# A change to a kernel

A Trainium2 kernel in raw Bass. Each change is traced through the code before it is run; then its result is given, and at the end why.

## The inputs

From the reference program:

~~~python
D_MODEL = 1024
BATCH = 1
SEQ = 256
DEPTH = 1
DEC_BATCH = 1
DEC_SEQ = 1024
PAST_LEN = 512
GRID_W = 64
HEAD_DIM = 128
N_HEADS = D_MODEL // HEAD_DIM
N_KV_HEADS = N_HEADS // 4
Q_BLOCK = 128
ROPE_THETA = 10000.0
ATTN_W = N_HEADS * HEAD_DIM
KV_W = N_KV_HEADS * HEAD_DIM
POOL_WINDOWS = (2, 4, 8, 16)
POOL_GROUPS = len(POOL_WINDOWS)
POOL_W = D_MODEL // 2
POOL_GC = POOL_W // POOL_GROUPS
IN_W = ATTN_W + 2 * KV_W + POOL_W + 2 * D_MODEL
N_EXP_GROUPS = 4
EXP_PER_GROUP = 4
N_EXPERTS = N_EXP_GROUPS * EXP_PER_GROUP
TOP_K = 2
D_EXPERT = 256
EPS = 1e-6
kernel_name = "hybrid_diffusion_prefix_gqa_pool_hiermoe_step"
_drawn_inputs = setup_inputs
def setup_inputs(seed: int = 0) -> dict:
    key = jax.random.key(seed)
    ks = jax.random.split(key, 26)
    f32 = jnp.float32
    nrm = lambda k, shape, s: jax.random.normal(k, shape, f32) * s
    return {
        'x_prompt': nrm(ks[0], (BATCH, SEQ, D_MODEL), 1.0),
        'x_sample': nrm(ks[1], (DEC_BATCH, DEC_SEQ, D_MODEL), 1.0),
        'cache_k': nrm(ks[2], (DEC_BATCH, DEPTH, PAST_LEN, N_KV_HEADS, HEAD_DIM), 1.0),
        'cache_v': nrm(ks[3], (DEC_BATCH, DEPTH, PAST_LEN, N_KV_HEADS, HEAD_DIM), 1.0),
        'c': nrm(ks[4], (DEC_BATCH, D_MODEL), 1.0),
        'c_ctx': nrm(ks[5], (D_MODEL,), 1.0),
        'norm1_g': 1.0 + nrm(ks[6], (DEPTH, D_MODEL), 0.02),
        'norm2_g': 1.0 + nrm(ks[7], (DEPTH, D_MODEL), 0.02),
        'w_ada': nrm(ks[8], (DEPTH, D_MODEL, 6 * D_MODEL), 0.5 * D_MODEL ** -0.5),
        'b_ada': nrm(ks[9], (DEPTH, 6 * D_MODEL), 0.02),
        'w_in': nrm(ks[10], (DEPTH, D_MODEL, IN_W), D_MODEL ** -0.5),
        'q_norm_g': 1.0 + nrm(ks[11], (DEPTH, HEAD_DIM), 0.02),
        'k_norm_g': 1.0 + nrm(ks[12], (DEPTH, HEAD_DIM), 0.02),
        'w_pool': nrm(ks[13], (DEPTH, POOL_GROUPS, POOL_GC, POOL_GC), POOL_GC ** -0.5),
        'pool_scale': 1.0 + nrm(ks[14], (DEPTH, POOL_W), 0.02),
        'w_branch_a': nrm(ks[15], (DEPTH, ATTN_W, D_MODEL), ATTN_W ** -0.5),
        'w_branch_b': nrm(ks[16], (DEPTH, POOL_W, D_MODEL), POOL_W ** -0.5),
        'w_out': nrm(ks[17], (DEPTH, D_MODEL, D_MODEL), D_MODEL ** -0.5),
        'w_router_group': nrm(ks[18], (DEPTH, D_MODEL, N_EXP_GROUPS), D_MODEL ** -0.5),
        'w_router_expert': nrm(ks[19], (DEPTH, D_MODEL, N_EXPERTS), D_MODEL ** -0.5),
        'w_exp_gate': nrm(ks[20], (DEPTH, N_EXPERTS, D_MODEL, D_EXPERT), D_MODEL ** -0.5),
        'w_exp_up': nrm(ks[21], (DEPTH, N_EXPERTS, D_MODEL, D_EXPERT), D_MODEL ** -0.5),
        'w_exp_down': nrm(ks[22], (DEPTH, N_EXPERTS, D_EXPERT, D_MODEL), D_EXPERT ** -0.5),
        'final_norm_g': 1.0 + nrm(ks[23], (D_MODEL,), 0.02),
    }
def setup_inputs(seed=0):
    import zlib
    import numpy as np
    out = dict(_drawn_inputs(seed))
    spreads = {}
    factors = {'cache_k': 8.0,
     'cache_v': 8.0,
     'norm1_g': 2.887,
     'norm2_g': 5.567,
     'q_norm_g': 8.0,
     'k_norm_g': 3.092,
     'pool_scale': 8.0,
     'final_norm_g': 2.902}
    for name, (base, spread) in spreads.items():
        noise = np.random.default_rng([zlib.crc32(name.encode()), seed]).standard_normal(out[name].shape)
        drawn = base * np.exp(spread * noise) if base else spread * noise
        out[name] = __import__('jax').numpy.asarray(drawn.astype(out[name].dtype))
    for name, factor in factors.items():
        out[name] = (out[name] * factor).astype(out[name].dtype)
    return out
~~~

## The kernel

This version passes the check below. Parts that the changes do not touch are left out, as marked.

~~~python
from collections import namedtuple
from contextlib import ExitStack
import numpy as np
import concourse.bass as bass
from concourse import mybir
ALU = mybir.AluOpType
ACT = mybir.ActivationFunctionType
AX = mybir.AxisListType
F32 = mybir.dt.float32
F32R = mybir.dt.float32r
I32 = mybir.dt.int32
P = 128
D = 1024
CTX, LAT, PAST = 256, 1024, 512
TOK = CTX + LAT
TILES = TOK // P
CTX_TILES = CTX // P
# ... lines 18 to 23 left out
EG, EPG, NE, FE = 4, 4, 16, 256
NR = EG + NE
# ... lines 26 to 36 left out
HOME = 2
HOMES = HOME * NE
WHOLE = float(3 << 22)
SPARE = max(min(k * -(-(TOK - HOME * P) // P), (2 * TOK - (HOME * P - P + 1) * k) // P) for k in range(1, NE + 1))
SLOTS = HOMES + SPARE
Unit = namedtuple("Unit", "u kv tok par keys key0")
class Tally:
    def __init__(self, eng, sem):
        self.eng, self.sem, self.n, self.extra = eng, sem, 0, 0
    def step(self, ins):
        ins.then_inc(self.sem, 1)
        self.n += 1
        self.eng.wait_ge(self.sem, self.extra + self.n)
    def enter(self, i, per):
        self.start, self.per, self.extra = self.n, per, i * per
    def leave(self, count):
        assert self.n - self.start == self.per, (self.n - self.start, self.per)
        self.n, self.extra = self.start + self.per * count, 0
def build(nc, io, last_block=99):
    with ExitStack() as ctx:
        base = (nc.sbuf_base + 31) // 32 * 32
        def at(name, shape, dt, off):
            return nc.alloc_sbuf_tensor_at(name, shape, dt, offset=base + off)
# ... lines 60 to 65 left out
        RA, RHL, RKV, RW, RS, RC = 0, 40 * KB, 120 * KB, 176 * KB, 200 * KB, 205 * KB
        psum = ctx.enter_context(nc.psum_tensor("psum", [P, 4096], F32))
# ... lines 68 to 82 left out
        ssq = small("ssq", [P, TILES])
        rstd = small("rstd", [P, TILES])
        rt = small("rt", [P, TILES])
# ... lines 86 to 118 left out
        sq = [at(f"sq{j}", [P, TOK], F32, RKV + (40 + 5 * j) * KB) for j in range(2)]
# ... lines 120 to 160 left out
        with nc.Block() as block:
# ... lines 162 to 420 left out
            def _(act):
# ... lines 422 to 442 left out
                def split(n, j):
                    act.wait_ge(s["w_in0"], 16 * (n + 1))
                    act.wait_ge(s[f"mm{j}"], n)
                    nc.scalar.copy(w_hi[j][:], w_raw[:, :, j * P:(j + 1) * P]).then_inc(s[f"w_hi{j}"], 1)
# ... lines 447 to 519 left out
                def short_exp(z):
                    act.wait_ge(s["s_neg_max"], z + 1)
                    act.wait_ge(s["s_turned"], 2 * z)
                    for g in range(GRP):
                        nc.scalar.activation(sprob[:, g, :], psum[:, AUX[0] + CTX * g:AUX[0] + CTX * (g + 1)], ACT.Exp,
                                             bias=short_nmax[:, g:g + 1], scale=SCALE, accum_out=short_sum[:, g:g + 1]).then_inc(s["s_exped"], 1)
# ... lines 526 to 566 left out
            def _(pool):
                def split(n, j):
                    pool.wait_ge(s[f"w_hi{j}"], n + 1)
                    nc.gpsimd.tensor_tensor(w_lo[j][:], w_raw[:, :, j * P:(j + 1) * P], w_hi[j][:], ALU.subtract).then_inc(s[f"w_lo{j}"], 1)
# ... lines 571 to 584 left out
                for j in range(2):
# ... lines 586 to 589 left out
                    nc.gpsimd.tensor_tensor(kraw[j][:, CTX:TOK], kraw[j][:, CTX:TOK], cos[:], ALU.mult).then_inc(s["q_cos"], 1)
                for j in range(2):
                    pool.wait_ge(s["k_hi"], j + 1)
                    nc.gpsimd.tensor_tensor(kT_lo[:, j, 0:TOK], kraw[j][:], kT_hi[:, j, 0:TOK], ALU.subtract).then_inc(s["k_lo"], 1)
                split(L0, 1)
                def short_split(z):
# ... lines 596 to 603 left out
                    nc.gpsimd.tensor_tensor(sq_lo[:], q, sq_hi[:], ALU.subtract).then_inc(s["s_q"], 1)
                for z in range(SHORTS):
                    short_split(z)
                    if z == 0:
                        pool.wait_ge(s["cache_hi"], 1)
                        nc.gpsimd.tensor_tensor(kT_lo[:, :, TOK:KEYS], kc_raw[:], kT_hi[:, :, TOK:KEYS], ALU.subtract).then_inc(s["cache_lo"], 1)
            @block.vector
            def _(dve):
# ... lines 612 to 626 left out
                dve.wait_ge(s["consts"], 32)
# ... lines 628 to 660 left out
                def low(k):
                    dve.wait_ge(s["h_hi_r"], k + 1)
                    nc.vector.tensor_tensor(h_lo[:, k, :], xnT[:, k, :], h_hi[:, k, :], ALU.subtract).then_inc(s["h_lo_r"], 1)
                for t in range(0, TILES, 2):
# ... lines 665 to 668 left out
                    for u in (t, t + 1):
                        nc.vector.tensor_scalar(xt[:, u, :], xt[:, u, :], rstd[:, u:u + 1], None, ALU.mult).then_inc(s["x_scaled"], 1)
# ... lines 671 to 779 left out
                def short_norm(z):
                    dve.wait_ge(s["s_exped"], GRP * (z + 1))
                    own.step(nc.vector.reciprocal(short_inv[:], short_sum[:]))
                    nc.vector.tensor_tensor(sprob[:], sprob[:], short_inv[:].unsqueeze(2).broadcast_to([P, GRP, CTX]), ALU.mult).then_inc(s["s_normed"], 1)
# ... lines 784 to 818 left out
        A_AT = (RW + 16 * KB, RW + 8 * KB)
# ... lines 820 to 827 left out
        mh = [at(f"mh{j}", [P, KC, P], F32R, A_AT[j]) for j in range(2)]
        ml = [at(f"ml{j}", [P, KC, P], F32R, A_AT[j] + 4 * KB) for j in range(2)]
        x1 = at("x1", [P, TILES, D], F32, RHL)
        gt1_row, m2_row, sh2_row = ([at(f"{n}{q}", [P, KC, P], F32, RHL + (o + 4 * q) * KB) for q in range(2)]
                                    for n, o in (("gt1_row", 40), ("m2_row", 48), ("sh2_row", 56)))
        h2 = [at(f"h2_{j}", [P, D], F32, RHL + (64 + 4 * j) * KB) for j in range(2)]
        gt2_row = [at(f"gt2_row{q}", [P, KC, P], F32, RHL + (64 + 4 * q) * KB) for q in range(2)]
        x1T = at("x1T", [P, KC, P], F32, RHL + 72 * KB)
        route = at("route", [P, ROUTE_W], F32, RHL + 76 * KB)
        w_route = at("w_route", [P, KC, NR], F32, RHL + 79 * KB + 256)
        w_scaled = at("w_scaled", [P, 2, KC, NR], F32, RS)
        before_r = at("before_r", [P, P], F32R, RS + 1280)
        ones_r = at("ones_r", [P, P], F32R, RS + 1792)
# ... lines 841 to 847 stand in the diff
        GB_IN, WO_IN = 16, 32
        X_IN = [48] * KC + [16] * (TILES - KC)
        Y_IN = [n + 16 for n in X_IN]
        loaded = [sem(f"b3_loaded{k}") for k in range(6)]
        row_in = {(n, q): loaded[2 * i + q] for i, n in enumerate(("m2", "sh2", "gt1")) for q in range(2)}
        POOL_IN = 16
        ROW_IN = {"m2": 32, "sh2": 32, "gt1": 16}
        ROW_AT = {"gt1": 2 * KC, "sh2": 3 * KC, "gt2": 5 * KC, "m2": 6 * KC}
# ... lines 856 to 882 left out
        def over_units(eng, prologue, step, epilogue, own=None, per=0, merge_weights=lambda: None):
# ... lines 884 to 934 left out
        id_sum = routed("id_sum", [P, SLOTS])
        trash = routed("trash", [P, SLOTS])
        assert r_at[0] <= RC
        k_at = [RHL + 57 * KB]
        def kept(name, shape, dt):
            k_at[0] += (4 * int(np.prod(shape[1:])) + 31) // 32 * 32
            return at(name, shape, dt, k_at[0] - (4 * int(np.prod(shape[1:])) + 31) // 32 * 32)
        ids = kept("ids", [P, SLOTS], I32)
        wrow = kept("wrow", [P, SPARE], I32)
# ... lines 944 to 949 stand in the diff
        tabs = {}
        for n, w in ROUTE_TABLES:
            tabs[n] = route[:, o:o + w]
            o += w
        for n in "g_max e_sum e_dif e_w mask ranks onehot ids_ps weights_ps x_row dve_c".split():
# ... lines 955 to 958 left out
        dn_hi = [at(f"dn_hi{q}", [P, 2, D], F32R, RKV + (32 + 8 * q) * KB) for q in range(2)]
        dn_raw = [at(f"dn_raw{q}", [P, 2, D], F32, RKV + (48 + 8 * q) * KB) for q in range(2)]
        dn_lo = [at(f"dn_lo{q}", [P, 2, D], F32R, RKV + (48 + 8 * q) * KB) for q in range(2)]
        xg = [at(f"xg{j}", [P, D], F32, RA + (32 + 4 * j) * KB) for j in range(2)]
# ... lines 963 to 968 stand in the diff
        hid_hi = [at(f"hid_hi{j}", [P, 2, P], F32R, RHL + (52 + j) * KB) for j in range(2)]
        hid_lo = [at(f"hid_lo{j}", [P, 2, P], F32R, RHL + (54 + j) * KB) for j in range(2)]
        hidT = at("hidT", [P, 2, P], F32, RHL + 56 * KB)
        x_row = [kept(f"x_row{j}", [P, 1], I32) for j in range(2)]
        y_row = [kept(f"y_row{j}", [P, 1], I32) for j in range(2)]
        w_gu = io["w_gu"].rearrange("(e p) (k n) -> e p k n", p=P, n=2 * FE)
# ... lines 975 to 986 stand in the diff
                for r in range(4):
                    step(i, r)
            for r, more in enumerate((2, 2, 1, 0)):
                step(NE // 2 - 1, r, more)
        LG, SHIFT, RANKS, COUNTS, IDS, WEIGHTS = 3072, 3584, 0, 512, 1024, 1536
        TURN = 2048
        with nc.Block() as block:
            @block.sync
            def _(sp):
# ... lines 996 to 1000 left out
                sp.wait_ge(s["c_st"], 32)
                for q in range(2, 4):
# ... lines 1003 to 1011 stand in the diff
                for k in range(2, 4):
                    sp.dma_start(pool_raw[k][:], io["poolT"][k]).then_inc(loaded[k], 16)
                def load_gb(c):
                    sp.wait_ge(s["m_at_hi"], c + 1)
                    sp.wait_ge(s["m_at_lo"], c + 1)
                    sp.dma_start(merged[:, c, :], io["gates"][KC + c]).then_inc(landed[c], 16)
# ... lines 1018 to 1030 left out
                def load_wo(k):
                    sp.dma_start(wo_raw[k][:], io["w_out"][k]).then_inc(landed[k], 16)
                def load_x(t):
# ... lines 1034 to 1039 stand in the diff
                load_gb(0)
                load_gb(1)
                load_gb(2)
# ... lines 1043 to 1084 left out
                for t in range(TILES):
                    if t == TILES - 3:
                        sp.wait_ge(s["m_mh"], TILES + 1)
# ... lines 1088 to 1096 stand in the diff
                    if g == 0:
                        pe.wait_ge(s["a_q_lo_r"], x.u + 1)
                    if not first_unit(x):
# ... lines 1100 to 1155 left out
                def step(w, x, n, second=False):
                    for g in range(GRP):
                        block_(w, g)
                        if g < GRP - 1:
                            head(x, g + 1)
                    if n is not None:
                        head(n, 0)
                    tail(w)
# ... lines 1164 to 1203 left out
                def turn(t):
                    pe.wait_ge(s["m_o_x1"], t + 1)
# ... lines 1206 to 1209 left out
                def logit(t):
# ... lines 1211 to 1278 left out
            def _(act):
                def head(x, g):
# ... lines 1281 to 1285 left out
                    nc.scalar.activation(prob[x.par][:, g, 0:x.keys], psum[:, scores_at(x, g):scores_at(x, g) + x.keys], ACT.Exp, bias=nmax[:, x.par, g:g + 1],
                                         scale=SCALE, accum_out=esum[:, x.par, g:g + 1]).then_inc(s["a_exped"], 1)
# ... lines 1288 to 1298 left out
                def step(w, x, n, second=False):
                    for g in range(GRP):
                        high(w, 3 * g + 1)
                        high(w, 3 * g + 2)
                        if g < GRP - 1:
                            high(w, 3 * g + 3)
                            head(x, g + 1)
                        if second:
                            v_high(1, g)
                    row(w)
                    if n is not None:
                        head(n, 0)
                    high(x, 0)
# ... lines 1312 to 1334 left out
                nc.scalar.copy(q_hi[0][:], qT[:, 0:GRP, CTX:CTX + P]).then_inc(s["a_q_hi_r"], 1)
# ... lines 1336 to 1358 left out
                for c in range(KC):
                    act.wait_ge(landed[c], WO_IN)
# ... lines 1361 to 1363 left out
                def high(t, ks=slice(0, KC)):
                    nc.scalar.copy(mh[t % 2][:, ks, :], merged[:, ks, t * P:(t + 1) * P]).then_inc(s["m_mh"], 1)
# ... lines 1366 to 1376 left out
                for t in range(TILES):
# ... lines 1378 to 1380 left out
                    act.wait_ge(s["m_o_x1"], t + 1)
                    nc.scalar.activation(h2[t % 2][:], x1[:, t, :], ACT.Square, accum_out=ssq[:, t:t + 1]).then_inc(s["m_sq"], 1)
                    act.wait_ge(s["m_sq"], t + 1)
                    nc.scalar.activation(rstd[:, t:t + 1], ssq[:, t:t + 1], ACT.Sqrt, bias=eps[:], scale=1.0 / D).then_inc(s["m_rt"], 1)
                    act.wait_ge(s["m_turned"], t + 1)
                    act.wait_ge(s["m_logit"], t)
                    nc.scalar.copy(x1T[:].rearrange("p k n -> p (k n)"), psum[:, TURN:TURN + D]).then_inc(s["m_x1T"], 1)
# ... lines 1388 to 1395 left out
            def _(pool):
                def split(x):
                    if not isinstance(x.u, int) or x.u > 1:
                        pool.wait_ge(s["a_scored"], 12 * x.u - 12)
                    q = qT[:, x.kv * GRP:(x.kv + 1) * GRP, bass.ds(x.tok, P)]
                    pass_wait(pool)
                    nc.gpsimd.tensor_copy(q_hi[x.par][:], q).then_inc(s["a_q_hi_r"], 1)
                    pool.wait_ge(s["a_q_hi_r"], x.u + 1)
                    pass_wait(pool)
                    nc.gpsimd.tensor_tensor(q_lo[x.par][:], q, q_hi[x.par][:], ALU.subtract).then_inc(s["a_q_lo_r"], 1)
                def step(w, x, n, second=False):
                    if n is not None:
                        split(n)
                def merge_weights():
                    nc.gpsimd.memset(stage[:, 0:D], 0.0).then_inc(s["a_zero"], 1)
# ... lines 1411 to 1415 left out
                for j in range(2):
                    pool.wait_ge(s["r_x_row"], j + 1)
                    pass_wait(pool)
                    nc.gpsimd.indirect_dma_start(xg[j][:], None, io["h2d"], bass.IndirectOffsetOnAxis(x_row[j][:], 0)).then_inc(s[f"e_xg{j}"], 16)
            @block.vector
            def _(dve):
# ... lines 1422 to 1433 left out
                def low(x, c):
                    b, g = c % 3, c // 3
                    dve.wait_ge(s[f"a_t_hi{b}"], uses(x, g) + 1)
                    nc.vector.tensor_tensor(pT_lo[b][g % 2][:], psum[:, TP + 512 * b:TP + 512 * b + 512], pT_hi[b][g % 2][:],
                                            ALU.subtract).then_inc(s[f"a_t_lo{b}"], 1)
# ... lines 1439 to 1448 left out
                def v_low(kv, g):
                    v = split_rows(kv, g)
                    dve.wait_ge(s["a_v_hi"], GRP * kv + g + 1)
                    nc.vector.tensor_tensor(v_lo[v], vals[v], v_hi[v], ALU.subtract).then_inc(s["a_v_lo"], 1)
                def step(w, x, n, second=False):
                    for g in range(GRP):
                        low(w, 3 * g + 1)
                        if g < GRP - 1:
                            head(x, g + 1)
                        elif n is not None:
                            head(n, 0)
                        low(w, 3 * g + 2)
                        if g < GRP - 1:
                            low(w, 3 * g + 3)
                        if second:
                            v_low(1, g)
                    inverse_sums(x)
                    out(w)
                    low(x, 0)
# ... lines 1468 to 1476 left out
                def pool_low(k):
                    dve.wait_ge(s["m_pl_hi"], k + 1)
                    nc.vector.tensor_tensor(pool_lo[:, k, :], pool_raw[k][:], pool_hi[:, k, :], ALU.subtract).then_inc(s["m_pl_lo"], 1)
# ... lines 1480 to 1487 left out
                def merge_weights():
                    for q in range(2):
                        dve.wait_ge(s["m_b_hi"], q + 1)
                        nc.vector.tensor_tensor(wb_lo[q][:], wb_raw[q][:], wb_hi[q][:], ALU.subtract).then_inc(s["m_b_lo"], 1)
                dve.sem_inc(s["a_pv_out"], 1)
                dve.wait_ge(s["a_q_hi_r"], 1)
                nc.vector.tensor_tensor(q_lo[0][:], qT[:, 0:GRP, CTX:CTX + P], q_hi[0][:], ALU.subtract).then_inc(s["a_q_lo_r"], 1)
                over_units(dve, prologue, step, epilogue, own, 24, merge_weights=merge_weights)
                own = Tally(dve, s["r_dve_c"])
                tt, ts = nc.vector.tensor_tensor, nc.vector.tensor_scalar
# ... lines 1498 to 1501 left out
                def h_low(c):
                    dve.wait_ge(s["m_at_hi"], c + 1)
                    tt(h_lo[:, c, :], qT[:, c, :], h_hi[:, c, :], ALU.subtract).then_inc(s["m_at_lo"], 1)
                def b_low(n):
                    dve.wait_ge(s["m_b_hi"], n + 1)
                    tt(wb_lo[n % 4][:], wb_raw[n % 4][:], wb_hi[n % 4][:], ALU.subtract).then_inc(s["m_b_lo"], 1)
                def a_low(n):
                    dve.wait_ge(s["m_a_hi"], n + 1)
                    tt(wa_lo[n % 2][:], wa_raw[n % 2][:], wa_hi[n % 2][:], ALU.subtract).then_inc(s["m_a_lo"], 1)
                h_low(0)
                for c in range(KC):
# ... lines 1513 to 1518 left out
                    dve.wait_ge(landed[c], GB_IN)
# ... lines 1520 to 1523 left out
                def wo_low(k):
                    dve.wait_ge(s["m_wo_hi"], k + 1)
                    tt(wo_lo[k][:], wo_raw[k][:], wo_hi[k][:], ALU.subtract).then_inc(s["m_wo_lo"], 1)
                def gated(c, g, w):
# ... lines 1528 to 1530 left out
                for c in range(KC - 1):
# ... lines 1532 to 1538 left out
                    tt(merged[:, c, :], merged[:, c, :], stage[:], ALU.add).then_inc(s["m_merged"], 1)
                wo_low(KC - 1)
                def low(t, n, ks=slice(0, KC)):
                    dve.wait_ge(s["m_mh"], n)
                    tt(ml[t % 2][:, ks, :], merged[:, ks, t * P:(t + 1) * P], mh[t % 2][:, ks, :], ALU.subtract).then_inc(s["m_ml"], 1)
# ... lines 1544 to 1546 left out
                for g, w in GROUPS:
                    gated(KC - 1, g, w).then_inc(s["m_last"], 1)
# ... lines 1549 to 1551 left out
                for q in range(2):
                    tt(w_scaled[:, q, :, :], w_route[:], m2[:, :, q:q + 1].broadcast_to([P, KC, NR]), ALU.mult).then_inc(s["m_w_scaled"], 1)
                rows = "p k n -> p (k n)"
                def add_out(t):
# ... lines 1556 to 1562 left out
                    dve.wait_ge(landed[t], X_IN[t])
                    tt(x1[:, t, :], x1[:, t, :], h2[t % 2][:], ALU.add).then_inc(s["m_o_x1"], 1)
# ... lines 1565 to 1573 left out
                def modulate(t):
# ... lines 1575 to 1578 left out
                    tt(h2[t % 2][:], h2[t % 2][:], sh2_row[q][:].rearrange(rows), ALU.add).then_inc(s["m_h2"], 1)
# ... lines 1580 to 1652 left out
                flat = pos[:].rearrange("p c t -> p (c t)")
# ... lines 1654 to 1670 left out
                own.step(tt(past[:], tabs["slot"][:, 0:SPARE].unsqueeze(2).broadcast_to([P, SPARE, NE]),
                            ends[:].unsqueeze(1).broadcast_to([P, SPARE, NE]), ALU.is_ge))
                own.step(nc.vector.reduce_sum(owner[:], past[:], AX.X))
                own.step(ts(owner[:], owner[:], float(NE - 1), float(P), ALU.min, ALU.mult))
                own.step(tt(owner[:], owner[:], tabs["row"].broadcast_to([P, SPARE]), ALU.add))
                own.step(nc.vector.tensor_copy(wrow[:], owner[:]))
                own.step(nc.vector.tensor_copy(n_spare[:], ends[:, NE - 1:NE]))
# ... lines 1678 to 1683 stand in the diff
        with nc.Block() as block:
            @block.sync
            def _(sp):
                def load_gu(i, q):
                    sp.wait_ge(s["e_gu"], 4 * i + 2 * q - 2)
                    sp.dma_start(gu_raw[q][:], w_gu[bass.ds(2 * i + q, 1)].rearrange("o p k n -> p (o k) n")).then_inc(s[f"e_gu_in{q}"], 16)
                def load_dn(i, q):
                    sp.wait_ge(s["e_down"], 4 * i + 2 * q - 2)
                    sp.dma_start(dn_raw[q][:], w_dn[bass.ds(2 * i + q, 1)].rearrange("o p k n -> p (o k) n")).then_inc(s[f"e_dn_in{q}"], 16)
# ... lines 1693 to 1695 left out
                for q in range(2):
                    sp.dma_start(gt2_row[q][:], row_of("gt2", q)).then_inc(s["f_rows"], 16)
# ... lines 1698 to 1702 left out
            def _(pool):
                own = Tally(pool, s["e_pool_c"])
                def load_x(a, j):
                    pass_wait(pool)
                    own.step(nc.gpsimd.tensor_copy(x_row[j][:], ids[:, bass.ds(a, 1)]))
                    pass_wait(pool)
# ... lines 1709 to 1715 stand in the diff
                    nc.gpsimd.indirect_dma_start(io["y_sum"], bass.IndirectOffsetOnAxis(y_row[j][:], 0), yst[j][:], None,
                                                 compute_op=ALU.add).then_inc(s[f"e_y_st{j}"], 16)
                for a in range(2):
                    pool.wait_ge(s["e_turned"], a + 1)
                    load_x(a + 2, a)
                with pool.Fori(0, NE // 2 - 1) as i:
                    own.enter(i, 8)
# ... lines 1723 to 1729 left out
                for j in range(2):
                    pool.wait_ge(s[f"e_y_st{j}"], 16 * NE)
            @block.tensor
            def _(pe):
# ... lines 1734 to 1759 left out
                def turn_hidden(i, r):
# ... lines 1761 to 1763 left out
                    for c in range(2):
                        mm = pe.transpose(psum[:, HT_PS + c * P:HT_PS + (c + 1) * P], hid[j][:, c * P:(c + 1) * P], ident[:])
                    mm.then_inc(s["e_hid_turned"], 1)
                def down(i, r):
                    a, j, q = 4 * i + r, r % 2, r // 2
# ... lines 1769 to 1775 stand in the diff
                            pe.wait_ge(s["e_hid_lo"], a + 1)
                        for h in range(2):
                            for c in range(2):
                                mm = pe.matmul(psum[:, Y_PS + 512 * h:Y_PS + 512 * (h + 1)], x[j][:, c, :], w[q][:, c, 512 * h:512 * (h + 1)],
                                               start=(n == 0 and c == 0), stop=(n == 2 and c == 1))
                    mm.then_inc(s["e_down"], 1)
                def step(i, r, more=2):
                    if more > 0:
                        gate_up(i, r + 1)
                    turn_hidden(i, r)
                    if more > 1:
                        turn(i + (r + 2) // 4, (r + 2) % 4)
                    down(i, r)
# ... lines 1789 to 1792 left out
            def _(act):
                def x_high(i, r):
# ... lines 1795 to 1798 left out
                    nc.scalar.copy(x_hi[r % 2][:].rearrange("p k n -> p (k n)"), psum[:, XT_PS:XT_PS + D]).then_inc(s["e_x_hi"], 1)
                def sigmoid(i, r):
# ... lines 1801 to 1804 left out
                        act.wait_ge(s["e_hid"], a - 1)
                    nc.scalar.activation(sig[j][:], psum[:, GU_PS[j]:GU_PS[j] + FE], ACT.Sigmoid).then_inc(s["e_sig"], 1)
# ... lines 1807 to 1816 stand in the diff
                def dn_high(i, q):
                    act.wait_ge(s[f"e_dn_in{q}"], 16 * (i + 1))
                    nc.scalar.copy(dn_hi[q][:], dn_raw[q][:]).then_inc(s[f"e_dn_hi{q}"], 1)
                def step(i, r, more=2):
                    hidden_high(i, r)
                    if more > 1:
# ... lines 1823 to 1829 stand in the diff
                        dn_high(i + (r + 2) // 4, (r + 2) // 2 % 2)
                x_high(0, 0)
                x_high(0, 1)
                dn_high(0, 0)
                gu_high(0, 1)
                sigmoid(0, 0)
# ... lines 1836 to 1842 stand in the diff
                    tt(x_lo[r % 2][:].rearrange(v), psum[:, XT_PS:XT_PS + D], x_hi[r % 2][:].rearrange(v), ALU.subtract).then_inc(s["e_x_lo"], 1)
                def hidden(i, r):
# ... lines 1845 to 1847 left out
                    tt(sig[j][:], sig[j][:], psum[:, GU_PS[j]:GU_PS[j] + FE], ALU.mult).then_inc(s["e_hid_s"], 1)
# ... lines 1849 to 1851 left out
                    tt(hid[j][:], sig[j][:], psum[:, GU_PS[j] + FE:GU_PS[j] + 2 * FE], ALU.mult).then_inc(s["e_hid"], 1)
                def hidden_low(i, r):
                    dve.wait_ge(s["e_hid_hi"], 4 * i + r + 1)
# ... lines 1855 to 1864 stand in the diff
                def gu_low_rest(i, q):
                    dve.wait_ge(s[f"e_gu_hi{q}"], i + 1)
                    tt(gu_lo[q][:, GU_FIRST:KC, :], gu_raw[q][:, GU_FIRST:KC, :], gu_hi[q][:, GU_FIRST:KC, :], ALU.subtract).then_inc(s[f"e_gu_lp{q}"], 1)
                def dn_low(i, q):
                    dve.wait_ge(s[f"e_dn_hi{q}"], i + 1)
                    tt(dn_lo[q][:], dn_raw[q][:], dn_hi[q][:], ALU.subtract).then_inc(s[f"e_dn_lo{q}"], 1)
                def step(i, r, more=2):
                    hidden_low(i, r)
                    if more > 1:
                        x_low(i + (r + 2) // 4, (r + 2) % 4)
                    if more > 0:
                        hidden(i, r + 1)
                    y_out(i, r)
                    if r % 2 and not isinstance(i, int):
                        gu_low(i + 1, r // 2)
                    if r == 0:
                        gu_low_rest(i, 1)
                    if r == 2 and not isinstance(i, int):
                        gu_low_rest(i + 1, 0)
                    if r % 2 == 0 and more > 1:
                        dn_low(i + (r + 2) // 4, (r + 2) // 2 % 2)
                gu_low(0, 0)
                gu_low_rest(0, 0)
                x_low(0, 0)
                x_low(0, 1)
# ... lines 1890 to 1896 stand in the diff
                body()
        with nc.Block() as block:
            @block.gpsimd
            def _(pool):
                own = Tally(pool, s["o_pool_c"])
                def body():
                    with pool.Fori(0, SPARE) as i:
                        own.enter(i, 3)
# ... lines 1905 to 1907 left out
                        for dst, rows, index in ((xg[0][:], io["h2d"], x_row[0]), (gu_raw[0][:].rearrange("p k n -> p (k n)"), io["w_gu"], x_row[1]),
                                                 (dn_raw[0][:].rearrange("p k n -> p (k n)"), io["w_dn"], x_row[1])):
                            pass_wait(pool)
                            nc.gpsimd.indirect_dma_start(dst, None, rows, bass.IndirectOffsetOnAxis(index[:], 0)).then_inc(s["o_in"], 16)
                        own.step(nc.gpsimd.tensor_copy(y_row[0][:], out_ids[:, bass.ds(i + HOMES, 1)]))
                        pool.wait_ge(s["o_y"], i + 1)
                        pass_wait(pool)
                        nc.gpsimd.indirect_dma_start(io["y_sum"], bass.IndirectOffsetOnAxis(y_row[0][:], 0), yst[0][:], None,
                                                     compute_op=ALU.add).then_inc(s["o_y_st"], 16)
# ... lines 1917 to 1920 left out
            def _(pe):
                def body():
                    with pe.Fori(0, SPARE) as i:
# ... lines 1924 to 1940 left out
                        mm.then_inc(s["o_down"], 1)
                if_spare(pe, body)
            @block.scalar
            def _(act):
                def body():
                    with act.Fori(0, SPARE) as i:
                        act.wait_ge(s["o_turned"], i + 1)
                        nc.scalar.copy(xT[:].rearrange("p k n -> p (k n)"), psum[:, XT_PS:XT_PS + D]).then_inc(s["o_xT"], 1)
                        act.wait_ge(s["o_gu"], i + 1)
# ... lines 1950 to 1957 stand in the diff
                def body():
                    with dve.Fori(0, SPARE) as i:
                        dve.wait_ge(s["o_sig"], i + 1)
# ... lines 1961 to 1980 stand in the diff
            @block.vector
# ... lines 1982 to 1993 stand in the diff
                    own.step(ts(a, ssq[:, t:t + 2], 1.0 / D, EPS, ALU.mult, ALU.add))
                    own.step(nc.vector.reciprocal(r, r))
                    own.step(tt(b, r, r, ALU.mult))
                    own.step(tt(b, b, a, ALU.mult))
# ... lines 1998 to 2015 stand in the diff
                    sp.dma_start(y[t][:], io["y_sum"][t * P:(t + 1) * P, :]).then_inc(landed[t], 16)
                    if t == 1:
# ... lines 2018 to 2024 stand in the diff
                ("col", P), ("row", 1), ("trash", SLOTS)]
ROUTE_W = sum(w for _, w in ROUTE_TABLES)
def route_tables():
    p, rep = np.arange(P), lambda v: np.broadcast_to(np.asarray(v).reshape(1, -1), (P, np.size(v)))
    tabs = {
# ... lines 2030 to 2032 left out
        "home": rep(np.arange(NE) * HOME * P),
# ... lines 2034 to 2091 left out
    io = {name: nc.dram_tensor("in_" + name, a.shape, f32, kind="ExternalInput").ap() for name, a in arrays.items()}
    for name, shape in (("y", (TOK, D)), ("out_k", (KV, HD, CTX)), ("out_v", (KV, HD, CTX))):
        io[name] = nc.dram_tensor(name, shape, f32, kind="ExternalOutput").ap()
    for name, shape in (("gates", (2 * KC, P, TOK)), ("poolT", (4, P, TOK)), ("rows", (14 * KC, P)), ("h2d", (TOK, D)), ("y_sum", (TOK + 2 * P, D))):
        io[name] = nc.dram_tensor(name, shape, f32).ap()
# ... lines 2097 to 2100 left out
~~~

## The check

Each version is built for the chip and then run in the instruction-level simulator with its race detector on. The run must end, and the outputs must be finite and agree with the reference within bounds. A version can fail by a data race, a semaphore race, a deadlock, NaN or inf, wrong values, a read of memory that it has not written, or a refusal by the build. The simulator fills memory that was never written with NaN and refuses most reads of bytes that still belong to an earlier tile.

## Change 1, to the kernel above

~~~diff
--- before.py
+++ after.py
@@ -841,7 +841,7 @@
         shift_logit = at("shift_logit", [P, 2, NR], F32, RS + 2304)
         logits = at("logits", [P, TILES, NR], F32, RS + 2560)
         for n in ("b_hi b_lo a_hi a_lo wo_hi wo_lo at_hi at_lo pl_hi pl_lo rows_ps rows_r rows_st mmB mmA b_out a_out a_in0 a_in1 ga_in merged last "
-                  "mh ml mmO o_gated o_x1 sq rt turned x1T logit cst_ps consts wr w_scaled casts h2 h2_st0 h2_st1").split():
+                  "mh ml mmO o_gated o_x1 sq rt turned x1T logit cst_ps consts wr w_scaled casts h2 h2_st0 h2_st1 x1_st").split():
             s["m_" + n] = sem("b3_" + n)
         b_in = [sem(f"b3_b_in{q}") for q in range(4)]
         landed = [sem(f"b3_landed{t}") for t in range(TILES)]
@@ -944,6 +944,7 @@
         n_spare = kept("n_spare", [P, 1], I32)
         out_ids = kept("out_ids", [P, SLOTS], I32)
         w_slot = kept("w_slot", [P, SLOTS], F32)
+        is_lat = kept("is_lat", [P, SLOTS], F32)
         w_top = kept("w_top", [P, 2, TILES], F32)
         assert k_at[0] <= RHL + 60 * KB
         o = 0
@@ -963,6 +964,7 @@
         x_hi = [at(f"x_hi{j}", [P, KC, P], F32R, RW + (8 + 4 * j) * KB) for j in range(2)]
         x_lo = [at(f"x_lo{j}", [P, KC, P], F32R, RW + (16 + 4 * j) * KB) for j in range(2)]
         xT = at("xT", [P, KC, P], F32, RW + 8 * KB)
+        gt2_slot = at("gt2_slot", [P, D], F32, RHL)
         yst = [at(f"yst{j}", [P, D], F32, RHL + (40 + 4 * j) * KB) for j in range(2)]
         sig = [at(f"sig{j}", [P, FE], F32, RHL + (48 + j) * KB) for j in range(2)]
         hid = [at(f"hid{j}", [P, FE], F32, RHL + (50 + j) * KB) for j in range(2)]
@@ -975,12 +977,12 @@
         w_dn = io["w_dn"].rearrange("(e p) (k n) -> e p k n", p=P, n=D)
         XT_PS, GU_PS, HT_PS, Y_PS = 0, (1024, 1536), 2048, 3072
         GU_FIRST = 6
-        for n in ("pool_c xg0 xg1 turned x_hi x_lo gu_in0 gu_in1 dn_in0 dn_in1 gu_hi0 gu_hi1 gu_lo0 gu_lo1 gu_lp0 gu_lp1 dn_hi0 dn_hi1 "
-                  "dn_lo0 dn_lo1 gu sig hid_s hid hid_turned hid_hi hid_lo down y_a y_d y_st0 y_st1").split():
+        for n in ("pool_c dve_c xg0 xg1 turned x_hi x_lo gu_in0 gu_in1 dn_in0 dn_in1 gu_hi0 gu_hi1 gu_lo0 gu_lo1 gu_lp0 gu_lp1 dn_hi0 dn_hi1 "
+                  "dn_lo0 dn_lo1 gu sig hid_s hid hid_turned hid_hi hid_lo down y_d y_st0 y_st1").split():
             s["e_" + n] = sem("b5_" + n)
         for n in "rows final".split():
             s["f_" + n] = sem("b6_" + n)
-        for n in "pool_c in turned xT gu sig hid_s hid hid_turned hidT down y y_st".split():
+        for n in "pool_c gt2 in turned xT gu sig hid_s hid hid_turned hidT down y y_st".split():
             s["o_" + n] = sem("b5b_" + n)
         def over_steps(eng, step):
             with eng.Fori(0, NE // 2 - 1) as i:
@@ -1003,9 +1005,9 @@
                     sp.dma_start(wb_raw[q][:], io["w_merge_b"][q]).then_inc(b_in[q], 16)
                 sp.dma_start(pool_raw[1][:], io["poolT"][1]).then_inc(loaded[1], 16)
                 sp.wait_ge(s["a_zero"], 1)
-                for t in range(TILES + 2):
+                for t in range(TILES, TILES + 2):
                     sp.dma_start(io["y_sum"][t * P:(t + 1) * P, :], stage[:, 0:D]).then_inc(s["a_fill"], 16)
-                sp.wait_ge(s["a_fill"], 16 * (TILES + 2))
+                sp.wait_ge(s["a_fill"], 32)
                 sp.dma_start(pool_raw[0][:], io["poolT"][0]).then_inc(loaded[0], 16)
                 for b in range(3):
                     sp.wait_ge(s[f"a_turned{b}"], GRP * 15)
@@ -1034,6 +1036,9 @@
                     sp.dma_start(x1[:, t, :], io["x"][t]).then_inc(landed[t], 16)
                 def load_row(name, dst, q):
                     sp.dma_start(dst[q][:], row_of(name, q)).then_inc(row_in[name, q], 16)
+                def store_x1(t):
+                    sp.wait_ge(s["m_o_x1"], t + 1)
+                    sp.dma_start(io["y_sum"][t * P:(t + 1) * P, :], x1[:, t, :]).then_inc(s["m_x1_st"], 16)
                 def store_h2(t):
                     sp.wait_ge(s["m_h2"], t + 1)
                     sp.dma_start(io["h2d"][t * P:(t + 1) * P, :], h2[t % 2][:]).then_inc(s[f"m_h2_st{t % 2}"], 16)
@@ -1088,9 +1093,11 @@
                         sp.wait_ge(s["m_ml"], TILES + 1)
                         for e in range(2):
                             sp.dma_start(gu_raw[e][:], w_gu[e:e + 1].rearrange("o p k n -> p (o k) n")).then_inc(s[f"e_gu_in{e}"], 16)
+                    store_x1(t)
                     store_h2(t)
                 for j in range(2):
                     sp.wait_ge(s[f"m_h2_st{j}"], 8 * TILES)
+                sp.wait_ge(s["m_x1_st"], 16 * TILES)
             @block.tensor
             def _(pe):
                 def head(x, g):
@@ -1678,6 +1685,7 @@
                 own.step(nc.vector.tensor_copy(id_sum[:], psum[:, IDS:IDS + SLOTS]))
                 own.step(nc.vector.scalar_tensor_tensor(trash[:], id_sum[:], 0.0, tabs["trash"], ALU.is_equal, ALU.mult))
                 own.step(nc.vector.scalar_tensor_tensor(out_ids[:], id_sum[:], -1.0, trash[:], ALU.add, ALU.add))
+                own.step(ts(is_lat[:], id_sum[:], float(CTX + 1), None, ALU.is_ge))
                 dve.wait_ge(s["r_weights_ps"], 1)
                 own.step(nc.vector.tensor_copy(w_slot[:], psum[:, WEIGHTS:WEIGHTS + SLOTS]))
                 own.step(tt(w_slot[:], w_slot[:], psum[:, WEIGHTS + SLOTS:WEIGHTS + 2 * SLOTS], ALU.add))
@@ -1709,7 +1717,6 @@
                     nc.gpsimd.indirect_dma_start(xg[j][:], None, io["h2d"], bass.IndirectOffsetOnAxis(x_row[j][:], 0)).then_inc(s[f"e_xg{j}"], 16)
                 def add_y(i, r):
                     a, j = 4 * i + r, r % 2
-                    pool.wait_ge(s["e_y_a"], a + 1)
                     pool.wait_ge(s["e_y_d"], a + 1)
                     own.step(nc.gpsimd.tensor_copy(y_row[j][:], out_ids[:, bass.ds(a, 1)]))
                     pass_wait(pool)
@@ -1769,7 +1776,6 @@
                     pe.wait_ge(s[f"e_dn_hi{q}"], i + 1)
                     pe.wait_ge(s[f"e_dn_lo{q}"], i + 1)
                     pe.wait_ge(s["e_hid_hi"], a + 1)
-                    pe.wait_ge(s["e_y_a"], a)
                     pe.wait_ge(s["e_y_d"], a)
                     for n, (x, w) in enumerate(((hid_hi, dn_hi), (hid_hi, dn_lo), (hid_lo, dn_hi))):
                         if n == 2:
@@ -1807,10 +1813,6 @@
                 def hidden_high(i, r):
                     act.wait_ge(s["e_hid_turned"], 4 * i + r + 1)
                     nc.scalar.copy(hid_hi[r % 2][:].rearrange("p c n -> p (c n)"), psum[:, HT_PS:HT_PS + FE]).then_inc(s["e_hid_hi"], 1)
-                def y_out(i, r):
-                    act.wait_ge(s["e_down"], 4 * i + r + 1)
-                    act.wait_ge(s[f"e_y_st{r % 2}"], 32 * i + 16 * (r // 2))
-                    nc.scalar.mul(yst[r % 2][:, 0:512], psum[:, Y_PS:Y_PS + 512], w_slot[:, bass.ds(4 * i + r, 1)]).then_inc(s["e_y_a"], 1)
                 def gu_high(i, q):
                     act.wait_ge(s[f"e_gu_in{q}"], 16 * (i + 1))
                     nc.scalar.copy(gu_hi[q][:], gu_raw[q][:]).then_inc(s[f"e_gu_hi{q}"], 1)
@@ -1823,7 +1825,6 @@
                         x_high(i + (r + 2) // 4, (r + 2) % 4)
                     if more > 0:
                         sigmoid(i, r + 1)
-                    y_out(i, r)
                     if r % 2 and not isinstance(i, int):
                         gu_high(i + 1, r // 2)
                     if r % 2 == 0 and more > 1:
@@ -1836,7 +1837,9 @@
                 over_steps(act, step)
             @block.vector
             def _(dve):
+                own = Tally(dve, s["e_dve_c"])
                 tt = nc.vector.tensor_tensor
+                flat = "p k n -> p (k n)"
                 def x_low(i, r):
                     dve.wait_ge(s["e_x_hi"], 4 * i + r + 1)
                     v = "p k n -> p (k n)"
@@ -1855,10 +1858,13 @@
                     v = "p c n -> p (c n)"
                     tt(hid_lo[r % 2][:].rearrange(v), psum[:, HT_PS:HT_PS + FE], hid_hi[r % 2][:].rearrange(v), ALU.subtract).then_inc(s["e_hid_lo"], 1)
                 def y_out(i, r):
+                    a = bass.ds(4 * i + r, 1)
+                    dve.wait_ge(s["e_y_d"], 4 * i + r)
+                    own.step(nc.vector.scalar_tensor_tensor(gt2_slot[:], gt2_row[1][:].rearrange(flat), is_lat[:, a], gt2_row[0][:].rearrange(flat),
+                                                            ALU.mult, ALU.add))
                     dve.wait_ge(s["e_down"], 4 * i + r + 1)
                     dve.wait_ge(s[f"e_y_st{r % 2}"], 32 * i + 16 * (r // 2))
-                    nc.vector.tensor_scalar(yst[r % 2][:, 512:1024], psum[:, Y_PS + 512:Y_PS + 1024], w_slot[:, bass.ds(4 * i + r, 1)], None,
-                                            ALU.mult).then_inc(s["e_y_d"], 1)
+                    nc.vector.scalar_tensor_tensor(yst[r % 2][:], psum[:, Y_PS:Y_PS + D], w_slot[:, a], gt2_slot[:], ALU.mult, ALU.mult).then_inc(s["e_y_d"], 1)
                 def gu_low(i, q):
                     dve.wait_ge(s[f"e_gu_hi{q}"], i + 1)
                     tt(gu_lo[q][:, 0:GU_FIRST, :], gu_raw[q][:, 0:GU_FIRST, :], gu_hi[q][:, 0:GU_FIRST, :], ALU.subtract).then_inc(s[f"e_gu_lo{q}"], 1)
@@ -1890,7 +1896,15 @@
                 dn_low(0, 0)
                 gu_low(0, 1)
                 hidden(0, 0)
-                over_steps(dve, step)
+                dve.wait_ge(s["f_rows"], 32)
+                own.step(tt(gt2_row[1][:], gt2_row[1][:], gt2_row[0][:], ALU.subtract))
+                with dve.Fori(0, NE // 2 - 1) as i:
+                    own.enter(i, 4)
+                    for r in range(4):
+                        step(i, r)
+                    own.leave(NE // 2 - 1)
+                for r, more in enumerate((2, 2, 1, 0)):
+                    step(NE // 2 - 1, r, more)
         def if_spare(eng, body):
             n = eng.value_load(n_spare[0:1, 0:1], min_val=0, max_val=SPARE)
             with eng.If(n > 0):
@@ -1950,8 +1964,6 @@
                         nc.scalar.activation(sig[0][:], psum[:, GU_PS[0]:GU_PS[0] + FE], ACT.Sigmoid).then_inc(s["o_sig"], 1)
                         act.wait_ge(s["o_hid_turned"], i + 1)
                         nc.scalar.copy(hidT[:].rearrange("p c n -> p (c n)"), psum[:, HT_PS:HT_PS + FE]).then_inc(s["o_hidT"], 1)
-                        act.wait_ge(s["o_down"], i + 1)
-                        nc.scalar.mul(yst[0][:], psum[:, Y_PS:Y_PS + D], w_slot[:, bass.ds(i + HOMES, 1)]).then_inc(s["o_y"], 1)
                 if_spare(act, body)
             @block.vector
             def _(dve):
@@ -1961,20 +1973,26 @@
                         nc.vector.tensor_tensor(sig[0][:], sig[0][:], psum[:, GU_PS[0]:GU_PS[0] + FE], ALU.mult).then_inc(s["o_hid_s"], 1)
                         dve.wait_ge(s["o_hid_s"], i + 1)
                         nc.vector.tensor_tensor(hid[0][:], sig[0][:], psum[:, GU_PS[0] + FE:GU_PS[0] + 2 * FE], ALU.mult).then_inc(s["o_hid"], 1)
+                        a = bass.ds(i + HOMES, 1)
+                        nc.vector.scalar_tensor_tensor(gt2_slot[:], gt2_row[1][:].rearrange("p k n -> p (k n)"), is_lat[:, a],
+                                                       gt2_row[0][:].rearrange("p k n -> p (k n)"), ALU.mult, ALU.add).then_inc(s["o_gt2"], 1)
+                        dve.wait_ge(s["o_gt2"], i + 1)
+                        dve.wait_ge(s["o_down"], i + 1)
+                        nc.vector.scalar_tensor_tensor(yst[0][:], psum[:, Y_PS:Y_PS + D], w_slot[:, a], gt2_slot[:], ALU.mult, ALU.mult).then_inc(s["o_y"], 1)
                 if_spare(dve, body)
         if last_block == 5:
             return dict(x1=x1)
         y = [at(f"y_{t}", [P, D], F32, RKV + 4 * t * KB) for t in range(TILES)]
         final_g = at("final_g", [P, D], F32, RA)
         junk = [at(f"junk{j}", [P, D], F32, RA + (4 + 4 * j) * KB) for j in range(2)]
-        for n in "gated sum sq rt normed st dve_c".split():
+        for n in "sq rt normed st dve_c".split():
             s["f_" + n] = sem("b6_" + n)
         with nc.Block() as block:
             @block.scalar
             def _(act):
                 for t in range(TILES):
-                    act.wait_ge(s["f_sum"], t + 1)
-                    nc.scalar.activation(junk[t % 2][:], x1[:, t, :], ACT.Square, accum_out=ssq[:, t:t + 1]).then_inc(s["f_sq"], 1)
+                    act.wait_ge(landed[t], Y_IN[t])
+                    nc.scalar.activation(junk[t % 2][:], y[t][:], ACT.Square, accum_out=ssq[:, t:t + 1]).then_inc(s["f_sq"], 1)
                     act.wait_ge(s["f_sq"], t + 1)
                     if t % 2:
                         nc.scalar.activation(rstd[:, t - 1:t + 1], ssq[:, t - 1:t + 1], ACT.Sqrt, bias=eps[:], scale=1.0 / D).then_inc(s["f_rt"], 1)
@@ -1982,12 +2000,6 @@
             def _(dve):
                 own = Tally(dve, s["f_dve_c"])
                 tt, ts = nc.vector.tensor_tensor, nc.vector.tensor_scalar
-                def gate(t):
-                    dve.wait_ge(landed[t], Y_IN[t])
-                    tt(y[t][:], y[t][:], gt2_row[int(t >= CTX_TILES)][:].rearrange("p k n -> p (k n)"), ALU.mult).then_inc(s["f_gated"], 1)
-                def join(t):
-                    dve.wait_ge(s["f_gated"], t + 1)
-                    tt(x1[:, t, :], x1[:, t, :], y[t][:], ALU.add).then_inc(s["f_sum"], 1)
                 def finish(t):
                     dve.wait_ge(s["f_rt"], t // 2 + 1)
                     r, a, b = rstd[:, t:t + 2], nsq[:, t:t + 2], ntmp[:, t:t + 2]
@@ -1998,18 +2010,10 @@
                     own.step(ts(b, b, -0.5, 1.5, ALU.mult, ALU.add))
                     own.step(tt(r, r, b, ALU.mult))
                     for u in (t, t + 1):
-                        nc.vector.scalar_tensor_tensor(x1[:, u, :], x1[:, u, :], rstd[:, u:u + 1], final_g[:], ALU.mult, ALU.mult).then_inc(s["f_normed"], 1)
-                dve.wait_ge(s["f_rows"], 32)
+                        nc.vector.scalar_tensor_tensor(y[u][:], y[u][:], rstd[:, u:u + 1], final_g[:], ALU.mult, ALU.mult).then_inc(s["f_normed"], 1)
+                dve.wait_ge(s["f_final"], 16)
                 for t in range(0, TILES, 2):
-                    gate(t)
-                    gate(t + 1)
-                    join(t)
-                    join(t + 1)
-                    if t == 2:
-                        dve.wait_ge(s["f_final"], 16)
-                    if t:
-                        finish(t - 2)
-                finish(TILES - 2)
+                    finish(t)
             @block.sync
             def _(sp):
                 for t in range(TILES):
@@ -2018,7 +2022,7 @@
                         sp.dma_start(final_g[:], io["final_g"].broadcast_to([P, D])).then_inc(s["f_final"], 16)
                 for t in range(TILES):
                     sp.wait_ge(s["f_normed"], t + 1)
-                    sp.dma_start(io["y"][t * P:(t + 1) * P, :], x1[:, t, :]).then_inc(s["f_st"], 16)
+                    sp.dma_start(io["y"][t * P:(t + 1) * P, :], y[t][:]).then_inc(s["f_st"], 16)
                 sp.wait_ge(s["f_st"], 16 * TILES)
         return {}
 ROUTE_TABLES = [("desc", EG), ("before", P), ("tile0", TILES), ("upto", NE * NE), ("home", NE), ("slot", SLOTS), ("token", TILES),
~~~

### Trace

1. The hunks in order.
- Semaphore m_x1_st is added.
- is_lat [P, SLOTS] joins the kept area, and gt2_slot [P, D] is placed at RHL.
- e_dve_c and o_gt2 are added, and e_y_a is removed.
- The zero fill of y_sum shrinks to row tiles 10 and 11, with a_fill waited at 32.
- store_x1 writes x1 tiles to y_sum rows 0..1279, and sync waits for 160 at the block's end.
- DVE writes is_lat from id_sum.
- Pool, PE and ACT drop e_y_a, and ACT drops y_out.
- DVE y_out builds gt2_slot and scales all of Y_PS (floats 3072..4095, banks 6 and 7).
- The DVE loop is written out with a Tally of 4 steps per trip.
- In the spare loop the y write moves from ACT to DVE.
- The last block normalises y[t] directly, without gate and join.

2. Space in the kept area. HOMES = 32. For SPARE, k = 1 gives min(8, 18) = 8, k = 2 gives min(16, 17) = 16 and k = 3 gives min(24, 16) = 16, so SLOTS = 48. The printed sizes are ids 192, wrow 64, n_spare 32, out_ids 192, w_slot 192, is_lat 192 and w_top 96, which makes 960 bytes. Four row buffers of 32 bring it to 1088 bytes from RHL + 57 KB, under the 60 KB assertion. The shifted buffers stay in the same 3 KB.

3. Does gt2_slot overwrite live data? It takes RHL 0..4 KB, which is x1 tile 0. x1 is read in its own block by Square, modulate and turn, and by the new store. `sp.wait_ge(s["m_x1_st"], 16 * TILES)` requires 160, exactly ten stores of 16, before that block ends. The expert and final blocks no longer read x1. Neighbours such as yst at RHL + 40 KB and gt2_row at RHL + 64 KB lie apart. The address is free.

4. What does y_sum hold before the accumulates? Rows 1280..1535 get zeros from stage, waited at 2 * 16 = 32. Rows 0..1279 get x1. store_x1(0) waits for m_o_x1 at 1, store_x1(5) for 6 and store_x1(9) for 10. DVE attaches this increment to the final `tt(x1[:, t, :], x1[:, t, :], h2[t % 2][:], ALU.add)`. Several stores share m_x1_st, but the only wait is for the full 160, so the partial-count hazard in the Trainium skill's page on DMA does not arise. Every y_sum row is written before an accumulate reads it.

5. Can store_x1 stall sync? The following `store_h2(t)` waits for m_h2 of the same tile, which DVE computes from x1 after m_o_x1. The new wait is satisfied earlier than the old one, and no printed producer waits for m_x1_st. No cycle is added.

6. Is the gate chosen correctly? id_sum is token + 1, since out_ids adds -1, and is 0 for an empty slot. The test `>= CTX + 1` is 257, so token 255 gives 0 and token 256 gives 1. The old code chose row 1 for t >= 2, the same boundary. Row 1 becomes row1 - row0, and diff * is_lat + row0 restores row 0 or row 1. Slot columns carry one token per partition, matching the [P, 1] scalar. The sum x1 + Σ y * w * gt2 equals the old (Σ y * w) * gt2 + x1 up to rounding.

7. When do the gate rows arrive? sync loads both with f_rows += 16 each, and DVE waits for 32 before the subtraction. Could sync reach those loads only after its expert loop, leaving DVE blocked? Lines 1693-1695 before the loads and 1698-1702 after them are left out. The printed lines do not show a dependent loop ahead of the loads, so no cycle can be claimed. The subtraction is an own.step, so it completes before y_out reads the row.

8. The DVE Tally counts. The subtraction leaves n = 1. The first trip has start = 1 and extra = 0, and waits for 2, 3, 4, 5. A middle trip, i = 3, has extra = 12 and waits for 14..17. The last, i = 6, has extra = 24 and waits for 26..29. leave checks 4 steps and sets n = 1 + 28 = 29. The four epilogue slots wait for 30..33. Every count matches exactly one increment per y_out.

9. gt2_slot and yst reuse. For slot a, `dve.wait_ge(s["e_y_d"], 4 * i + r)` proves slot a - 1 has read gt2_slot before it is overwritten: 0 for slot 0, 13 for slot 13 and 31 for slot 31. own.step orders the new contents before the second instruction. The yst wait is 16 * (a // 2), covering the earlier DMA of the same parity. Pool waits for e_y_d at a + 1, which now covers all 1024 columns.

10. PSUM and operand legality. The second scalar_tensor_tensor has one PSUM input, one SBUF input and a pointer scalar. The Trainium skill's page on PSUM allows VectorE at most one tensor input from PSUM and does not count pointer scalars. All operands are fp32 and start at partition 0, with 1024 elements per partition on both sides. PE waits for e_y_d >= a before down(a), so banks 6 and 7 are not rewritten during slot a - 1's read. The two banks no longer have separate readers.

11. The removed ACT y_out also carried e_down waits. Does hidden_high now overwrite hid_hi too early? For slot a it waits for e_hid_turned at a + 1. PE issues that transpose after down(a - 1), and the Trainium skill's page on TensorE says matmuls complete in program order. The a - 2 read of the same buffer is therefore finished. x_high(a + 2) follows turn(a + 2), which follows gate_up(a + 1). dn_high is held by e_dn_in, and `load_dn` waits for e_down: for (i, 1) it waits for 4i, releasing the last use, slot 4i - 1. ACT's remaining writes stay ordered.

12. The spare loop. DVE writes gt2_slot with o_gt2, waits for i + 1, waits for o_down, then increments o_y. Can trip i overwrite gt2_slot while trip i - 1 reads it? Pool's trip i - 1 waits for o_y at i before its accumulate and the next gathers. The gathered x feeds the transpose, gate/up, sigmoid and then the o_sig wait on DVE. That chain orders the reuse, and yst[0] has the same dependence on pool's progress as before. The PE wait lines are left out, but ACT's former y write had no local store wait either; moving it to DVE removes no printed one.

13. The final block. ACT waits for landed[t] at Y_IN: X_IN is 48 for eight tiles and 16 for two, plus 16. m_x1_st is separate, so these totals are unchanged. DVE does not wait for landed itself, but `finish(t)` waits for f_rt at t // 2 + 1: 1 for t = 0, 3 for t = 4 and 5 for t = 8. ACT reaches it after both loads and both f_sq waits. The in-place y write therefore follows the Square reads. f_final at 16 precedes final_g, and stores use f_normed at t + 1. Each removed f_gated or f_sum producer has its printed waits removed too.

14. Ranking. No certain fault remains. The riskiest new access is the repeated gt2_slot write, closed by the e_y_d wait and the completed own.step. The residual uncertainty is sync's hidden lines around the gt2_row loads. The forecast is a pass.

Verdict before the run: it passes the check (chance of passing: 87 in 100).

### Result

The version passed the check. It also gave the right result on a Trainium2 chip.

## Why change 1 passed

A near version failed with a data race:

~~~text
RaceCondition: Single-core race (core 0)
WRITE(gt2_slot_3284) without proper synchronization with prior op READ(gt2_slot_3284) which is DVE instruction #1362, but this WRITE is only synchronized with DVE instructions through #1361.
[cut]
~~~

From that version to this one:

~~~diff
--- before.py
+++ after.py
@@ -1860,4 +1860,5 @@
                 def y_out(i, r):
                     a = bass.ds(4 * i + r, 1)
+                    dve.wait_ge(s["e_y_d"], 4 * i + r)
                     own.step(nc.vector.scalar_tensor_tensor(gt2_slot[:], gt2_row[1][:].rearrange(flat), is_lat[:, a], gt2_row[0][:].rearrange(flat),
                                                             ALU.mult, ALU.add))
~~~

`gt2_slot` is a single buffer. In the expert block every slot rewrites it with the `own.step` instruction, and the second `scalar_tensor_tensor` reads it into `yst`. Slot a's rewrite must therefore follow slot a-1's read.

The read increments `e_y_d`. `dve.wait_ge(s["e_y_d"], 4 * i + r)` requires a completed reads before slot a writes: 0, 1, 2 and so on.

`own.step` alone cannot give this. It waits only for the builder instruction, not for the reader after it. PE's `pe.wait_ge(s["e_y_d"], a)` would carry the fact back to DVE through `e_down`, but DVE waits for `e_down` only after the rewrite.

The near version lacks exactly the first wait. Its message names a WRITE of `gt2_slot_3284` against the prior READ, DVE #1362, with synchronization only through #1361. Likely #1361 is the `own.step` build and #1362 the `yst` instruction of the slot before.

The deciding rule comes from the message: issue order on DVE does not count as synchronization of a write after a read. The Trainium skill's page on VectorE measures same-engine read-after-write as unsafe but does not settle this case. The near version's behaviour on a chip: not run.

The trace in hindsight. Step 9 decided it: it named the `e_y_d` wait, and its values recount as 0, 13 and 31 for slots 0, 13 and 31. Step 14 picked the same access as the riskiest.



Step 7 left open whether the left-out sync lines delay the `gt2_row` loads; the finished run shows that they cause no deadlock. Step 12 rested partly on left-out PE and Pool lines of the spare loop. The passing check leaves no race reported there, though no printed line shows whether these inputs enter that loop.

To carry over. When a change adds a single scratch buffer that one VectorE instruction fills and the next reads in every slot, check that a wait that proves the reader complete, or an explicit drain, precedes the next fill; a wait on the fill itself does not cover the reader.
